# A change to a kernel

A Trainium2 kernel in raw Bass. Each change is traced through the code before it is run; then its result is given, and at the end why.

## The inputs

From the reference program:

~~~python
D_MODEL = 1024
BATCH = 1
SEQ = 256
DEPTH = 2
DEC_BATCH = 1
DEC_SEQ = 32
PAST_LEN = 256
CHUNK = 64
D_RNN = D_MODEL
RNN_BLOCKS = 16
RNN_BW = D_RNN // RNN_BLOCKS
CONV_W = 4
RG_C = 8.0
HEAD_DIM = 64
N_Q_HEADS = D_MODEL // HEAD_DIM
N_KV_HEADS = 2
GQA = N_Q_HEADS // N_KV_HEADS
WINDOW = 128
WIN_CHUNKS = WINDOW // CHUNK
ROPE_THETA = 10000.0
N_EXPERTS = 64
TOP_K = 8
N_GROUPS = 8
TOPK_GROUPS = 4
D_EXPERT = 256
D_SHARED = 256
ROUTED_SCALE = 2.5
MOE_BLOCK = 128
DN_ALPHA = (2 * DEPTH) ** 0.25
DN_BETA = (8 * DEPTH) ** -0.25
LN_EPS = 1e-5
Q_OFF = D_RNN
K_OFF = Q_OFF + N_Q_HEADS * HEAD_DIM
V_OFF = K_OFF + N_KV_HEADS * HEAD_DIM
GR_OFF = V_OFF + N_KV_HEADS * HEAD_DIM
GA_OFF = GR_OFF + D_MODEL
IN_COLS = GA_OFF + D_MODEL
kernel_name = 'hawk_swa_moe_streaming_step'
~~~

The reference program's inputs, by name, type and shape:

~~~text
x_prompt: float32 [1, 256, 1024]
x_sample: float32 [1, 32, 1024]
cache_k: float32 [2, 1, 128, 2, 64]
cache_v: float32 [2, 1, 128, 2, 64]
state_h: float32 [2, 1, 1024]
state_conv: float32 [2, 1, 3, 1024]
w_in: float32 [2, 1024, 4352]
conv_w: float32 [2, 4, 1024]
conv_b: float32 [2, 1024]
w_a: float32 [2, 16, 64, 64]
b_a: float32 [2, 1024]
w_x: float32 [2, 16, 64, 64]
b_x: float32 [2, 1024]
a_param: float32 [2, 1024]
sinks: float32 [2, 16]
w_br_rnn: float32 [2, 1024, 1024]
w_br_attn: float32 [2, 1024, 1024]
w_out: float32 [2, 1024, 1024]
ln1_g: float32 [2, 1024]
ln1_b: float32 [2, 1024]
w_router: float32 [2, 1024, 64]
e_bias: float32 [2, 64]
w1: float32 [2, 64, 1024, 256]
w3: float32 [2, 64, 1024, 256]
w2: float32 [2, 64, 256, 1024]
ws1: float32 [2, 1024, 256]
ws3: float32 [2, 1024, 256]
ws2: float32 [2, 256, 1024]
ln2_g: float32 [2, 1024]
ln2_b: float32 [2, 1024]
~~~

## The kernel

This version passes the check below. Parts that the changes do not touch are left out, as marked.

~~~python
from contextlib import ExitStack
import concourse.bass as bass
from concourse import mybir
F32 = mybir.dt.float32
F32R = mybir.dt.float32r
I32 = mybir.dt.int32
ALU = mybir.AluOpType
ACT = mybir.ActivationFunctionType
AX_X = mybir.AxisListType.X
P = 128
D = 1024
KC = D // P
TP, TS = 256, 32
T = TP + TS
TOK = [(0, 128), (128, 128), (256, 32)]
NT = len(TOK)
HD = 64
# ... lines 18 to 21 left out
NE, TOPK, NG, TOPG = 64, 8, 8, 4
# ... lines 23 to 27 left out
WIN = 128
# ... lines 29 to 35 left out
CAP = 64
SWAP = (0, 1, 5, 6)
FILL = (0, 1, 4, 5, 6, 7, 2, 3)
QUAD = 4
# ... lines 40 to 44 left out
V_CW, V_CB, V_BA, V_BX, V_AP, V_G1, V_B1, V_G2, V_B2, V_H0, V_CS = 0, 4, 5, 6, 7, 8, 9, 10, 11, 12, 13
NV = 16
# ... lines 47 to 51 left out
NCONST = _n
BIG = 1.0e30
MARK = -3.0e38
Z_RNN, Z_K, Z_V, Z_QL, Z_GATE, Z_OUT, Z_FILL1, Z_SH2, Z_FILL2, Z_N = 0, 8, 9, 10, 34, 50, 58, 66, 74, 82
Z_DEEP = 6
Z_HALF = Z_N // 2
Z_FIRST = KC // 2
# ... lines 59 to 63 left out
D_IN, D_KV, D_Q, D_G, D_BR, D_OUT, D_ROUTER = 0, 4, 5, 9, 17, 25, 29
# ... lines 65 to 69 left out
VECTOR_DMAS, CACHED_DMAS = 11, 6
# ... lines 71 to 87 left out
def build(nc, inp, out, depth, alpha):
    with ExitStack() as ctx:
        def sb(name, shape, dt=F32, scope=ctx):
            return scope.enter_context(nc.sbuf_tensor(name, shape, dt))
# ... lines 92 to 96 left out
        ps = ctx.enter_context(nc.psum_tensor("ps", [P, 8, 512], F32))
        cst = sb("cst", [P, NCONST])
        C = {k: cst[:, C_AT[k]:C_AT[k] + w] for k, w in CONSTS.items()}
        ident = C["ident"]
        parts_r = low_place("parts", [P, QUAD * 3 * KC * DE])
        experts = sb("experts", [P, QUAD, 3, KC * DE])
        dense_lo = low_place("dense_lo", [P, RING, KC * 256])
        dense = sb("dense", [P, RING, KC * 256])
        xT = sb("xT", [P, KC, T])
        prm_all = sb("prm_all", [P, depth, NV * KC])
        gperm_all = sb("gperm_all", [P, depth, 2, KC])
        ebias_all = sb("ebias_all", [P, depth, NE])
        sink_all = sb("sink_all", [P, depth, NQ])
        kcT_all = sb("kcT_all", [P, depth, WIN])
        kcS_all = sb("kcS_all", [P, depth, WIN])
        vc_all = sb("vc_all", [P, depth, NKV * HD])
        sinkP = sb("sinkP", [P, depth, KC, 2, 2])
        sinkS = sb("sinkS", [P, depth, 2, 2])
        c8 = sb("c8", [P, 2, depth, KC])
        fold = sb("fold", [P, NE])
        stats_of = sb("stats_of", [P, NT, 2, 6])
        mv = sb("mv", [P, NT, 2])
        gate = sb("gate", [P, NT, NE])
        rank = sb("rank", [P, NT, NE])
        rounds = sb("rounds", [P, 2], I32)
        small = sb("small", [P, 4, depth, KC])
# ... lines 123 to 132 left out
        S = sb("S", [P, 2, 2, 3 * P], scope=s1)
        PTa = sb("PTa", [P, 2, 2, 3 * P], scope=s1)
        kT = sb("kT", [P, T], scope=s1)
        v = sb("v", [P, NT, NKV * HD], scope=s1)
# ... lines 137 to 147 left out
        ga_s = B3f[:, 0:KC * T].rearrange("p (c t) -> p c t", c=KC)
        hT = B2f[:, 0:KC * T].rearrange("p (c t) -> p c t", c=KC)
        mT = B4f[:, 0:KC * T].rearrange("p (c t) -> p c t", c=KC)
        yP = hT
        u_, a_, gx_, gl_ = (f[:, 0:KC * U].rearrange("p (c t) -> p c t", c=KC) for f in (B2f, B2f, B3f, B4f))
        uF, aF, gxF, glF = (f[:, 0:KC * U] for f in (B2f, B2f, B3f, B4f))
# ... lines 154 to 164 stand in the diff
        hidT = sb("hidT", [P, ME, 2 * CAP], scope=s2)
        s2b = ExitStack()
        rt = sb("rt", [P, NT, NE], scope=s2b)
        rt2 = sb("rt2", [P, NT, NE], scope=s2b)
        m8 = sb("m8", [P, NT, NG, 8], scope=s2b)
        gsp = sb("gsp", [P, NT, 12], scope=s2b)
# ... lines 171 to 174 left out
        sel = sb("sel", [P, NT, NE], scope=s2b)
        score = sb("score", [P, NT, NE], scope=s2b)
# ... lines 177 to 180 left out
        yh = sb("yh", [P, 2, D], F32R, scope=s2)
        yl = sb("yl", [P, 2, D], F32R, scope=s2)
        gsl = sb("gsl", [P, 2], scope=s2)
        ffT = sb("ffT", [P, KC, T], scope=s2)
        s2.close()
        lgT = ffT[:, 0, :]
        raw = B1f[:, 0:2 * depth * P].rearrange("p (k l c) -> p k l c", k=2, l=depth)
# ... lines 188 to 193 left out
        kS = experts[:, QUAD // 2:QUAD, :, :].rearrange("p e j x -> p (e j x)")[:, 2 * _w + 3 * _t:2 * _w + 3 * _t + T]
        as_f = lambda x: x.bitcast(F32)
        ident_in = sem("ident_in")
        consts_in = sem("consts_in")
        vectors_in = sem("vectors_in")
        cached_in = sem("cached_in")
        x_in = sem("x_in")
        rows_ready = sem("rows_ready")
        rows_kept = sem("rows_kept")
# ... lines 203 to 212 left out
        w13_in = [sem(f"w13_in{e}") for e in range(QUAD)]
        w2_in = [sem(f"w2_in{e}") for e in range(QUAD)]
        wax_zero = sem("wax_zero")
        wax_in = sem("wax_in")
        z_ready = [sem(f"z_ready{b}") for b in range(2)]
        z_free = [sem(f"z_free{b}") for b in range(2)]
        neg_abs = sem("neg_abs")
        exp_abs = sem("exp_abs")
# ... lines 221 to 260 left out
        tok_act = sem("tok_act")
# ... lines 262 to 266 left out
        xh_ready = sem("xh_ready")
        xl_ready = sem("xl_ready")
# ... lines 269 to 281 left out
        og_ready = sem("og_ready")
# ... lines 283 to 292 left out
        ohT_full = sem("ohT_full")
# ... lines 294 to 299 left out
        def wait_piece_used(eng, L, d):
            kind, at = PIECES[d]
            if d < D_KV:
                i = Z_RNN + 2 * d + 1
# ... lines 304 to 320 left out
            eng.wait_ge(z_ready[i % 2], z_count(L, i) + 1)
        def carry_wait(eng):
            eng.sem_inc(wait_carried[eng.engine], 1)
        @block.sync
        def _(sp):
            sp.dma_start(cst[:, 0:P], inp["consts"][:, 0:P]).then_inc(ident_in, 16)
# ... lines 327 to 333 stand in the diff
                full = slot.rearrange("p (k c) -> p k c", k=KC)
                s = dense_in[d % RING]
                rows = lambda w: w[bass.ds(L, 1)].rearrange("l (k p) c -> p (l k) c", p=P)
                if d >= RING:
                    wait_piece_used(sp, L, d - RING)
                elif L > 0:
                    sp.wait_ge(z_ready[1], Z_FIRST + L * Z_HALF - (Z_N - Z_SH2 - KC) // 2)
                if kind == "router":
                    dst = slot[:, 0:KC * NE].rearrange("p (k c) -> p k c", k=KC)
                    sp.dma_start(dst, rows(inp["w_router"])).then_inc(s, 16)
                elif kind == "s2":
                    dst = slot.rearrange("p (m c) -> p m c", m=ME)
                    sp.dma_start(dst, rows(inp["ws2"])).then_inc(s, 16)
                else:
                    w = {"in": "w_in", "br_rnn": "w_br_rnn", "br_attn": "w_br_attn", "out": "w_out", "s1": "ws1", "s3": "ws3"}[kind]
                    sp.dma_start(full, rows(inp[w])[:, :, at:at + 256]).then_inc(s, 16)
            def load_w13(L, i, es):
                for e in es:
                    at = L * NE + i * QUAD + e
                    for j, w in enumerate(("w1", "w3")):
                        src = inp[w].rearrange("l e (p k) c -> (l e) p (k c)", k=KC)[bass.ds(at, 1)]
                        sp.dma_start(experts[:, e, j, :], src.rearrange("o p x -> p (o x)")).then_inc(w13_in[e], 16)
            def load_w2(L, i, u):
                for e in (2 * u, 2 * u + 1):
                    at = L * NE + i * QUAD + e
                    src = inp["w2"].rearrange("l e (m p) c -> (l e) p m c", p=P)[bass.ds(at, 1)]
                    dst = experts[:, e, 2, :].rearrange("p (m c) -> p m c", m=ME)
                    sp.dma_start(dst, src.rearrange("o p m c -> p (o m) c")).then_inc(w2_in[e], 16)
            done = sp.alloc_register("quads_done")
            sp.reg_mov(done, 0)
# ... lines 364 to 369 stand in the diff
                    if d == EXPERTS_AFTER[0]:
                        sp.wait_ge(w2_done, FREE + q0 * 4)
                    for x, after in enumerate(EXPERTS_AFTER):
                        if d == after:
                            u, part = divmod(x, 3)
                            load_w2(L, 0, u) if part == 2 else load_w13(L, 0, (2 * u + part,))
                sp.wait_ge(rounds_set, L + 1)
                carry_wait(sp)
                nr = sp.value_load(rounds[0:1, 0:1], min_val=1, max_val=MAX_ROUNDS)
                with sp.Fori(1, nr * NQUAD) as t:
                    for u in range(2):
                        sp.wait_ge(w13_done, FREE + (q0 + t) * 2 + (u - 1))
                        load_w13(L, t % NQUAD, (2 * u, 2 * u + 1))
                        sp.wait_ge(w2_done, FREE + (q0 + t) * 4 + (2 * u - 2))
                        load_w2(L, t % NQUAD, u)
                sp.reg_add(done, done, nr * NQUAD)
            yp = out["y_prompt"].rearrange("b (t p) d -> t p (b d)", p=P)
            for t in range(NT - 1):
                sp.wait_ge(y_rows, t + 1)
                sp.dma_start(yp[t], tok[:, t, :]).then_inc(y_stored, 16)
            sp.wait_ge(y_rows, NT)
            sp.dma_start(out["y_sample"].rearrange("b t d -> (b t) d"), tok[0:TS, 2, :]).then_inc(y_stored, 16)
# ... lines 392 to 397 stand in the diff
                pool.dma_start(gperm_all[:, :, j, :], inp[name].rearrange("l (p k) -> p l k", k=KC)).then_inc(cached_in, 16)
            wide = lambda w: w.rearrange("(o l) n -> o l n", o=1).to_broadcast((P, depth, w.shape[1]))
            pool.dma_start(ebias_all[:, :, :], wide(inp["e_bias"])).then_inc(cached_in, 16)
            pool.dma_start(sink_all[:, :, :], wide(inp["sinks"])).then_inc(cached_in, 16)
            for L in range(depth):
                for b in range(2):
                    pool.wait_ge(z_free[b], Z_FIRST + L * Z_HALF)
# ... lines 405 to 408 left out
                for j, w in enumerate(("w_x", "w_a")):
                    src = inp[w][bass.ds(L, 1)].rearrange("l (c g) i o -> g i (l c) o", g=2)
                    for g in range(2):
                        pool.dma_start(wax[g * HD:g * HD + HD, j, :, g * HD:g * HD + HD], src[g]).then_inc(wax_in, 16)
                pool.wait_ge(z_free[Z_V % 2], z_count(L, Z_V) + 1)
# ... lines 414 to 431 left out
            for b in range(2):
                pool.wait_ge(z_ready[b], z_count(depth - 1, Z_SH2 + KC))
            carry_wait(pool)
            for name, dst in (("ln2_g", last_g), ("ln2_b", last_b)):
                pool.dma_start(dst, wide(inp[name])[:, depth - 1, :]).then_inc(affine_in, 16)
        @block.tensor
        def _(pe):
            mm, transpose = nc.tensor.matmul, nc.tensor.transpose
            def bank_of(L, i):
                if Z_DEEP <= i < Z_GATE:
                    pe.wait_ge(z_free[i % 2], z_count(L, i - Z_DEEP) + 1)
                elif i >= Z_GATE:
                    pe.wait_ge(z_free[i % 2], z_count(L, i))
                return ps[:, z_bank(i), :]
            def over_features(bank, d, col, rhs, n):
                w = dense[:, d % RING, :].rearrange("p (k c) -> p k c", k=KC)
                for k in range(KC):
                    last = mm(bank[:, 0:n], w[:, k, col:col + P], rhs(k), start=k == 0, stop=k == KC - 1)
                return last
# ... lines 451 to 465 left out
            def fill_xT(wait):
                wait(0)
                wait(1)
                for c in range(KC):
                    for t, (at, n) in enumerate(TOK[:-1]):
                        transpose(ps[:, FILL[c], at:at + n], tok[0:n, t, c * P:c * P + P], ident[0:n, 0:n])
                at, n = TOK[-1]
                for c in range(KC):
                    transpose(ps[:, FILL[c], at:at + n], tok[0:n, NT - 1, c * P:c * P + P], ident[0:n, 0:n])\
                        .then_inc(z_ready[c % 2], 1)
            def turn_chunk(src, t, c):
                at, n = TOK[t]
                return transpose(ps[0:n, 2 + 2 * t + c // 4, c % 4 * P:c % 4 * P + P], src[:, c, at:at + n], ident)
# ... lines 479 to 484 left out
            def keep_clock(bank, n):
                for _ in range(n):
                    mm(ps[:, bank, :], ident, cst[:, 0:512], start=True, stop=True)
            for s in (w13_done, w2_done, c_full, ohT_full, hid_turned, xg_full):
                pe.sem_inc(s, FREE)
# ... lines 490 to 516 stand in the diff
                piece(L, D_KV)
                over_features(bank_of(L, Z_K), D_KV, 0, xk, T).then_inc(z_ready[Z_K % 2], 1)
                bank = bank_of(L, Z_V)
                w = dense[:, D_KV % RING, :].rearrange("p (k c) -> p k c", k=KC)
                for t, (at, n) in enumerate(TOK):
                    for k in range(KC):
                        last = mm(bank[0:n, t * P:t * P + P], xT[:, k, at:at + n], w[:, k, P:2 * P], start=k == 0, stop=k == KC - 1)
                last.then_inc(z_ready[Z_V % 2], 1)
                pe.wait_ge(wax_in, (L + 1) * 64)
                for c in range(KC):
                    i = z_q(c)
                    over_parts(L, bank_of(L, i), D_Q + c // 2, c % 2 * P, x_hi, x_lo).then_inc(z_ready[i % 2], 1)
                    pe.wait_ge(u_ready, L * KC + c + 1)
                    for j in range(2):
                        i = z_lru(c, j)
                        mm(bank_of(L, i)[:, 0:U], wax[:, j, c, :], u_[:, c, :], start=True, stop=True).then_inc(z_ready[i % 2], 1)
                for b in range(2):
                    pe.wait_ge(z_free[b], z_count(L, Z_GATE))
                def gate_chunks(ms):
                    for m in ms:
                        if m >= KC:
                            over_parts(L, bank_of(L, Z_GATE + m), D_G + m // 2, m % 2 * P, x_hi, x_lo).then_inc(z_ready[m % 2], 1)
# ... lines 539 to 541 left out
                        over_features(bank_of(L, Z_GATE + m), D_G + m // 2, m % 2 * P, xk, T).then_inc(z_ready[m % 2], 1)
                def pair_scores(c):
# ... lines 544 to 547 left out
                    for h in range(2):
                        lo, hi = h * HD, h * HD + HD
# ... lines 550 to 554 left out
                transpose(ps[:, 7, 0:P], kT[:, TP - WIN:TP], ident)
                transpose(ps[0:TS, 7, P:2 * P], kT[:, TP:T], ident).then_inc(out_rows, 1)
                pe.wait_ge(keys_swapped, L + 1)
                for h in range(2):
                    lo, hi = h * HD, h * HD + HD
                    for a in range(2):
                        old, keys = (kcT_all, kT) if h == a else (kcS_all, kS)
# ... lines 562 to 569 left out
                for h in range(2):
                    for a in range(2):
                        p = S[:, 0, h, a * 160:a * 160 + 160]
                        transpose(ps[:, 4 + h, a * P:a * P + P], p[:, 0:WIN], ident)
                        last = transpose(ps[0:TS, 4 + h, (2 + a) * P:(3 + a) * P], p[:, WIN:WIN + TS], ident)
# ... lines 575 to 577 left out
                pe.wait_ge(z_free[Z_V % 2], z_count(L, Z_V) + 1)
# ... lines 579 to 621 left out
                transpose(ps[0:8 * KC, 7, 0:P], st[:, :, :].rearrange("p v c -> p (v c)"), ident).then_inc(out_rows, 1)
# ... lines 623 to 631 left out
                for m in range(KC):
                    ready = (lambda k: pe.wait_ge(m_lo_ready, L * KC + k + 1)) if m == 0 else None
                    over_parts(L, bank_of(L, Z_OUT + m), D_OUT + m // 2, m % 2 * P, m_hi, m_lo, ready).then_inc(z_ready[m % 2], 1)
# ... lines 635 to 640 left out
                for c in range(4, KC):
                    pe.wait_ge(z_free[c % 2], z_count(L, Z_OUT + c) + 1)
# ... lines 643 to 646 left out
                for b in range(2):
                    pe.wait_ge(z_free[b], z_count(L, Z_OUT + KC))
                keep_clock(0, 5)
                pe.wait_ge(tok_act, (2 * L + 1) * NT)
# ... lines 651 to 654 left out
                for k in range(KC):
                    pe.wait_ge(z_free[k % 2], z_count(L, Z_FILL1 + k) + 1)
# ... lines 657 to 676 left out
                def shared_down():
# ... lines 678 to 681 left out
                    for c in range(KC):
# ... lines 683 to 685 left out
                        last.then_inc(z_ready[c % 2], 1)
                    for b in range(2):
                        pe.wait_ge(z_free[b], z_count(L, Z_SH2 + KC))
                def gather(n, added, js=range(4)):
                    pe.wait_ge(oh_ready, n + 1)
                    pe.wait_ge(c_added, FREE + added * KC)
                    for j in js:
                        for k in (2 * j, 2 * j + 1):
                            o = ps[:, SWAP[j], k % 2 * 256:k % 2 * 256 + 256]
                            x = slice(k * P, k * P + P)
                            if k == 0:
                                pe.wait_ge(xh_ready, (L + 1) * NT)
                                pe.wait_ge(xl_ready, (L + 1) * NT)
# ... lines 699 to 790 left out
                if L < depth - 1:
                    pe.wait_ge(tok_act, (2 * L + 2) * NT)
                    pe.wait_ge(tok_dve, 2 * L + 2)
                    fill_xT(lambda c: bank_of(L, Z_FILL2 + c))
        @block.scalar
        def _(act):
            activation = nc.scalar.activation
            act.sem_inc(hidT_ready, FREE)
            def rows_of(w, at, n):
                act.dma_start(raw[at * KC:(at + n) * KC, 0, :, :], w).then_inc(vectors_in, 16)
            rows_of(inp["conv_w"].rearrange("l j (c p) -> (j c) l p", p=P), V_CW, CONV_W)
            for at, name in ((V_CB, "conv_b"), (V_BA, "b_a"), (V_BX, "b_x"), (V_AP, "a_param"), (V_G1, "ln1_g"),
                             (V_B1, "ln1_b"), (V_G2, "ln2_g"), (V_B2, "ln2_b")):
                rows_of(inp[name].rearrange("l (c p) -> c l p", p=P), at, 1)
            rows_of(inp["state_h"].rearrange("l b (c p) -> (b c) l p", p=P), V_H0, 1)
            rows_of(inp["state_conv"].rearrange("l b j (c p) -> (b j c) l p", p=P), V_CS, CONV_W - 1)
            def z_item(L, i):
                act.wait_ge(z_ready[i % 2], z_count(L, i) + 1)
                if Z_K <= i < Z_GATE:
                    act.wait_ge(z_free[i % 2], z_count(L, i))
                return ps[:, z_bank(i), :]
            for c in range(0, KC, 2):
                act.wait_ge(z_ready[0], c // 2 + 1)
                activation(xT[:, c, :], ps[:, FILL[c], 0:T], ACT.Copy).then_inc(z_free[0], 1)
# ... lines 815 to 822 left out
            def norm_rows(L, k):
# ... lines 824 to 828 left out
                for t, (at, n) in enumerate(TOK):
# ... lines 830 to 832 left out
                    for h in range(2) if t < NT - 1 else (1,):
                        last = activation(tok[0:n, t, 512 * h:512 * h + 512], ps[0:n, 2 + 2 * t + h, :], ACT.Identity,
                                          bias=mv[0:n, t, 0:1], scale=mv[0:n, t, 1:2])
                    last.then_inc(tok_act, 1)
            def norm_back(L, g, b, first):
                for c in range(0, KC, 2):
                    act.wait_ge(z_ready[0], z_count(L, first + c) + 1)
                    bank = ps[:, FILL[c], :]
                    activation(xT[:, c, :], bank[:, 0:T], ACT.Identity, bias=prm_all[:, L, b * KC + c:b * KC + c + 1],
                               scale=prm_all[:, L, g * KC + c:g * KC + c + 1]).then_inc(z_free[0], 1)
# ... lines 843 to 851 stand in the diff
                    for b in range(2):
                        act.wait_ge(z_free[b], Z_FIRST - KC // 2 + L * Z_HALF + 2 * h + 2)
# ... lines 854 to 859 stand in the diff
                    activation(B1[:, m, CONV_W - 1:CONV_W - 1 + TP], bank[:, 0:TP], ACT.Copy)
                    activation(B1[:, m, XC - TS:XC], bank[:, TP:T], ACT.Copy).then_inc(z_free[m % 2], 1)
                    act.wait_ge(z_free[m % 2], z_count(L, Z_RNN + m) + 1)
                    act.wait_ge(xc_edges, L + 1)
                    activation(u_[:, m, :], B1[:, m, 0:U], ACT.Identity, bias=prm_all[:, L, V_CB * KC + m:V_CB * KC + m + 1],
                               scale=prm_all[:, L, V_CW * KC + m:V_CW * KC + m + 1]).then_inc(first_tap, 1)
                    if m in (3, 5, 7):
                        high_parts(L, m // 2 + 1)
                def turn_halves(i, c):
                    n = L * (KC + 1) + c + 1
                    act.wait_ge(z_ready[i % 2], z_count(L, i) + 1)
# ... lines 871 to 879 left out
                activation(v[0:TS, 2, :], bank[0:TS, 2 * P:3 * P], ACT.Copy).then_inc(z_free[Z_V % 2], 1)
                act.wait_ge(q_ready, L * (KC + 1) + 1)
                activation(kS[0:HD, :], kT[HD:P, :], ACT.Copy)
                activation(kS[HD:P, :], kT[0:HD, :], ACT.Copy).then_inc(keys_swapped, 1)
                for c in range(KC):
                    turn_halves(z_q(c), c)
                    for j, (dst, b) in enumerate(((gx_, V_BX), (gl_, V_BA))):
                        i = z_lru(c, j)
                        bank = z_item(L, i)
                        activation(dst[:, c, :], bank[:, 0:U], ACT.Sigmoid, bias=prm_all[:, L, b * KC + c:b * KC + c + 1])\
                            .then_inc(z_free[i % 2], 1)
                    if c in (1, 3):
                        high_parts(L, 5 + c // 2)
                def keep_gates(ms):
                    for m in ms:
                        bank = z_item(L, Z_GATE + m)
                        dst = gr_s[:, m, :] if m < KC else ga_s[:, m - KC, :]
                        activation(dst, bank[:, 0:T], ACT.Tanh, scale=0.5).then_inc(z_free[m % 2], 1)
                act.wait_ge(s_max, L * (KC + 1) + 1)
                for h in range(2):
                    for a in range(2):
                        x = 2 * h + a
                        activation(S[:, 0, h, a * 160:a * 160 + 160], ps[:, 2 + h, a * 160:a * 160 + 160], ACT.Exp,
                                   bias=ats[:, 0, 1, x:x + 1], scale=SCALE, accum_out=ats[:, 0, 2, x:x + 1])
                activation(ats[:, 0, 4, :], ats[:, 0, 3, :], ACT.Exp).then_inc(s_exp, 1)
                act.wait_ge(gxu, L + 1)
                for b in range(2):
                    act.wait_ge(z_free[b], z_count(L, Z_GATE))
                act.wait_ge(decay_set, 1)
                for c in range(KC):
                    activation(a_[:, c, :], gl_[:, c, :], ACT.Exp, scale=c8[:, 0, L, c:c + 1]).then_inc(act_own, 1)
# ... lines 911 to 926 left out
                def exponentials(c):
                    w = c % 2
                    act.wait_ge(s_max, L * (KC + 1) + c + 2)
                    for b, (lo, hi) in enumerate(((0, TP), (TP, TP + P))):
                        for h in range(2):
                            x = 2 * b + h
                            activation(S[:, w, h, lo:hi], S[:, w, h, lo:hi], ACT.Exp, bias=ats[:, w, 1, x:x + 1],
                                       scale=SCALE, accum_out=ats[:, w, 2, x:x + 1])
                    activation(ats[:, w, 4, :], ats[:, w, 3, :], ACT.Exp).then_inc(s_exp, 1)
# ... lines 936 to 965 left out
                norm_rows(L, 0)
                norm_back(L, V_G1, V_B1, Z_FILL1)
                def keep_high(t):
                    n = TOK[t][1]
                    activation(xh[0:n, t, :].rearrange("p (k f) -> p f k", k=KC),
# ... lines 971 to 977 stand in the diff
                activation(score[:, 0:2, :], ps[:, 2, 0:2 * NE].rearrange("p (t e) -> p t e", t=2), ACT.Sigmoid)
                activation(score[0:TS, 2, :], ps[0:TS, 2, 2 * NE:3 * NE], ACT.Sigmoid).then_inc(score_ready, 1)
                keep_high(2)
                act.wait_ge(kv_stored, (L + 1) * 64)
                act.wait_ge(sh_ready, L * 2 + 1)
# ... lines 983 to 1035 left out
                if L < depth - 1:
                    high_parts(L + 1, 0)
                norm_rows(L, 1)
                if L < depth - 1:
                    norm_back(L, V_G2, V_B2, Z_FILL2)
        @block.vector
        def _(dve):
            V = nc.vector
            steps = [0]
            def link(ins, plain=False):
                steps[0] += 1
                ins.then_inc(own, 1)
                dve.wait_ge(own, steps[0])
                if plain:
                    carry_wait(dve)
            def z_item(L, i):
                dve.wait_ge(z_ready[i % 2], z_count(L, i) + 1)
                if Z_K <= i < Z_GATE:
                    dve.wait_ge(z_free[i % 2], z_count(L, i))
                return ps[:, z_bank(i), :]
            for s in (hid_ready, yl_ready, ohT_ready, c_added):
                dve.sem_inc(s, FREE)
# ... lines 1058 to 1076 stand in the diff
                link(V.reciprocal(s2_, s2_))
                link(V.tensor_tensor(s_, e, s2_, ALU.mult))
                link(V.tensor_tensor(s2_, s_, s_, ALU.mult))
                link(V.tensor_scalar(p_, s2_, 1.0 / 17, 1.0 / 15, ALU.mult, ALU.add))
                for k in (13, 11, 9, 7, 5, 3, 1):
                    link(V.tensor_tensor(p_, p_, s2_, ALU.mult))
                    link(V.tensor_scalar(p_, p_, 1.0 / k, None, ALU.add))
                link(V.scalar_tensor_tensor(p_, p_, 2.0, s_, ALU.mult, ALU.mult))
                link(V.tensor_scalar(s_, ap, -1.0, 0.0, ALU.mult, ALU.max))
                link(V.tensor_tensor(p_, p_, s_, ALU.add))
                V.tensor_scalar(c8[:, 0, :, :], p_, -RG_C, None, ALU.mult)
                V.tensor_scalar(c8[:, 1, :, :], p_, RG_C, None, ALU.mult).then_inc(decay_set, 1)
            def sink_tables():
                dve.wait_ge(cached_in, CACHED_DMAS * 16)
                for l in range(depth):
# ... lines 1092 to 1095 left out
                for l in range(depth):
# ... lines 1097 to 1112 left out
            def stats(L, k, eps, second_halves=False):
# ... lines 1114 to 1119 left out
                def moments(t, n):
# ... lines 1121 to 1126 left out
                    V.tensor_scalar(mv[0:n, t, 1:2], mv[0:n, t, 1:2], eps, None, ALU.add).then_inc(var_ready, 1)
                def deviation(t, n):
                    dve.wait_ge(dev_ready, (2 * L + k) * NT + (t + 1))
                    stat(V.reciprocal(mv[0:n, t, 1:2], mv[0:n, t, 1:2]))
                    V.scalar_tensor_tensor(mv[0:n, t, 0:1], mv[0:n, t, 0:1], -1.0, mv[0:n, t, 1:2], ALU.mult, ALU.mult)\
# ... lines 1132 to 1139 left out
                V.tensor_scalar(tok[0:n, t, 0:512], ps[0:n, 2 + 2 * t, :], mv[0:n, t, 1:2], mv[0:n, t, 0:1],
                                ALU.mult, ALU.add).then_inc(tok_dve, 1)
            def norm_back(L, g, b, first):
                for c in range(1, KC, 2):
                    dve.wait_ge(z_ready[1], z_count(L, first + c) + 1)
                    bank = ps[:, FILL[c], :]
                    V.tensor_scalar(xT[:, c, :], bank[:, 0:T], prm_all[:, L, g * KC + c:g * KC + c + 1],
                                    prm_all[:, L, b * KC + c:b * KC + c + 1], ALU.mult, ALU.add).then_inc(z_free[1], 1)
# ... lines 1148 to 1150 left out
            for L in range(depth):
                for b in range(2):
                    dve.wait_ge(z_free[b], Z_FIRST + L * Z_HALF)
                prm = prm_all[:, L, :]
                for h in range(2):
                    c = slice(h * 4, h * 4 + 4)
                    dve.wait_ge(x_hi_ready, 2 * L + h + 1)
# ... lines 1158 to 1163 stand in the diff
                for c in range(KC):
                    dve.wait_ge(first_tap, L * KC + c + 1)
                    w = lambda j: prm[:, (V_CW + j) * KC + c:(V_CW + j) * KC + c + 1]
                    for j in range(1, CONV_W):
                        last = V.scalar_tensor_tensor(u_[:, c, :], B1[:, c, j:j + U], w(j), u_[:, c, :], ALU.mult, ALU.add)
                        if j < CONV_W - 1:
# ... lines 1170 to 1175 left out
                for c in range(-1, KC):
# ... lines 1177 to 1181 left out
                    V.tensor_tensor(dst, bank[:, 0:T], C["cos"], ALU.mult).then_inc(z_free[i % 2], 1)
                    link(V.tensor_tensor(rot[:, c % 2, :], rot[:, c % 2, :], C["sin"], ALU.mult))
                    dve.wait_ge(z_free[i % 2], z_count(L, i) + 1)
# ... lines 1185 to 1194 left out
                def soften(w, sinks, n):
                    m, nm, dif = ats[:, w, 0, :], ats[:, w, 1, :], ats[:, w, 3, :]
                    link(V.scalar_tensor_tensor(m, m, SCALE, sinks, ALU.mult, ALU.max))
                    link(V.tensor_scalar(nm, m, -1.0, None, ALU.mult))
                    V.tensor_tensor(dif, sinks, nm, ALU.add).then_inc(s_max, 1)
                def normalise(w, parts, n):
                    dve.wait_ge(s_exp, n)
                    den, rd = ats[:, w, 2, :], ats[:, w, 0, :]
                    link(V.tensor_tensor(den, den, ats[:, w, 4, :], ALU.add))
                    link(V.reciprocal(rd, den))
                    for x, s in enumerate(parts):
                        last = V.tensor_scalar(s, s, rd[:, x:x + 1], None, ALU.mult)
# ... lines 1207 to 1214 left out
                for b in range(2):
                    dve.wait_ge(z_free[b], z_count(L, Z_GATE))
                V.tensor_tensor(gxF, gxF, uF, ALU.mult).then_inc(gxu, 1)
                normalise(0, [S[:, 0, h, a * 160:a * 160 + 160] for h in range(2) for a in range(2)], n)
                for c in range(0, KC, 2):
                    dve.wait_ge(a_and_t, L * KC + c + 2)
                    link(V.tensor_tensor(tmp[:, :, :], a_[:, c:c + 2, :], a_[:, c:c + 2, :], ALU.mult))
                    V.scalar_tensor_tensor(gl_[:, c:c + 2, :], tmp[:, :, :], 1.0, gl_[:, c:c + 2, :], ALU.add, ALU.mult)\
# ... lines 1223 to 1240 left out
                link(V.tensor_tensor(gxF, gxF, glF, ALU.mult))
                h0 = prm[:, V_H0 * KC:V_H0 * KC + KC].rearrange("p (c o) -> p c o", o=1)
                link(V.tensor_copy(gx_[:, :, US - 1:US], h0))
                V.tensor_tensor_scan(glF, aF, gxF, 0.0, ALU.mult, ALU.add).then_inc(h_scan, 1)
# ... lines 1245 to 1274 left out
                dve.wait_ge(z_free[0], z_count(L, Z_OUT))
                dve.wait_ge(z_free[1], z_count(L, Z_OUT))
# ... lines 1277 to 1279 left out
                for j in range(KC // 2):
                    for m in (2 * j, 2 * j + 1):
                        dve.wait_ge(br_rnn_ready, L * KC + m + 1)
                        V.scalar_tensor_tensor(gr_s[:, m, :], gr_s[:, m, :], 1.0, ps[:, 2 + m % 2, 0:T], ALU.add, ALU.mult)
                    low_parts(L, F_BR + 2 * j + 2)
                    for m in (2 * j, 2 * j + 1):
                        dve.wait_ge(br_ready, L * KC + m + 1)
                        link(V.scalar_tensor_tensor(ga_s[:, m, :], ga_s[:, m, :], 1.0, ps[:, 4 + m % 2, 0:T], ALU.add, ALU.mult))
                        V.tensor_tensor(mT[:, m, :], gr_s[:, m, :], ga_s[:, m, :], ALU.add).then_inc(br_used, 1)
# ... lines 1289 to 1292 left out
                for m in range(KC):
                    bank = z_item(L, Z_OUT + m)
                    V.scalar_tensor_tensor(yP[:, m, :], xT[:, m, :], 2.0 * alpha, bank[:, 0:T], ALU.mult, ALU.add)\
                        .then_inc(z_free[m % 2], 1)
                    if m == 1 or m == 3:
                        low_parts(L, F_BR + 10 + m // 2)
                    if m == 5:
                        for t in range(NT):
                            half_moments(L, 0, t, 0, t + 1)
                stats(L, 0, 4.0 * LN_EPS, second_halves=True)
# ... lines 1303 to 1309 stand in the diff
                    low = xl[:, t, :] if t < NT - 1 else xh[TS:2 * TS, t, :]
                    V.tensor_tensor(low.rearrange("p (k f) -> p f k", k=KC),
# ... lines 1312 to 1321 stand in the diff
                dve.wait_ge(score_ready, L + 1)
                link(V.tensor_tensor(rt[:, :, :], score[:, :, :], b3(ebias_all[:, L, :], NE), ALU.add), plain=True)
                for t in range(NT):
                    for g in range(NG):
                        last = V.max(m8[:, t, g, :], rt[:, t, g * EPG:(g + 1) * EPG])
                link(last)
                link(V.tensor_tensor(gsp[:, :, 0:NG], m8[:, :, :, 0], m8[:, :, :, 1], ALU.add), plain=True)
# ... lines 1329 to 1338 left out
                link(V.tensor_tensor(r4(rt[:, :, :]), r4(rt[:, :, :]), gb, ALU.mult))
                link(V.tensor_scalar(gm[:, :, :], gm[:, :, :], BIG, -BIG, ALU.mult, ALU.add))
                link(V.tensor_tensor(r4(rt[:, :, :]), r4(rt[:, :, :]), gb, ALU.add), plain=True)
# ... lines 1342 to 1348 left out
                valid = C["valid"].rearrange("p (t o) -> p t o", o=1)
                V.tensor_tensor(sel[:, :, :], rt2[:, :, :], valid.to_broadcast((P, NT, NE)), ALU.mult).then_inc(sel_ready, 1)
                dve.wait_ge(sel_ready, L + 1)
                link(V.tensor_tensor(gate[:, :, :], score[:, :, :], sel[:, :, :], ALU.mult))
                link(V.tensor_reduce(rs[:, 0:NT], gate[:, :, :], AX_X, ALU.add))
                link(V.tensor_tensor(rs[:, 0:NT], rs[:, 0:NT], C["blank"], ALU.add))
# ... lines 1355 to 1361 stand in the diff
                link(V.tensor_scalar(rank[:, :, :], rank[:, :, :], -1.0, None, ALU.add))
                link(V.tensor_copy(rank[TS:2 * TS, NT - 1, :], rank[0:TS, NT - 1, :]))
                def one_hot(n, i):
                    dve.wait_ge(xg_full, FREE + n * 4)
                    shape = (P, NT, QUAD, CAP)
                    a = C["iota"].rearrange("p (o e s) -> p o e s", o=1, e=QUAD).to_broadcast(shape)
                    b = rank[:, :, bass.ds(i * QUAD, QUAD)].rearrange("p t (e o) -> p t e o", o=1).to_broadcast(shape)
                    V.tensor_tensor(oh[:, :, :].rearrange("p t (e s) -> p t e s", e=QUAD), a, b, ALU.is_equal)\
                        .then_inc(oh_ready, 1)
                def gated(n, i):
                    dve.wait_ge(oh_ready, n + 1)
                    dve.wait_ge(ohT_full, FREE + n * 2)
                    shape = (P, NT, QUAD, CAP)
                    a = oh[:, :, :].bitcast(F32).rearrange("p t (e s) -> p t e s", e=QUAD)
                    b = gate[:, :, bass.ds(i * QUAD, QUAD)].rearrange("p t (e o) -> p t e o", o=1).to_broadcast(shape)
                    V.tensor_tensor(og[:, :, :].rearrange("p t (e s) -> p t e s", e=QUAD), a, b, ALU.mult).then_inc(og_ready, 1)
                def hidden(n, u):
                    p = n * 2 + u
                    dve.wait_ge(silu_done, p + 1)
                    V.tensor_tensor(hid[:, :], ps[:, 2, DE:2 * DE], hid[:, :], ALU.mult).then_inc(hid_ready, 1)
                def keep_turned(n, u):
                    dve.wait_ge(ohT_full, FREE + n * 2 + (u + 1))
                    V.tensor_reduce(gsl[:, u:u + 1], ps[:, 7, 0:T], AX_X, ALU.add)
                    V.tensor_scalar(ohT[:, u, :], ps[:, 7, 0:T], 0.0, None, ALU.is_gt).then_inc(ohT_ready, 1)
                def low_part(n, u):
                    p = n * 2 + u
                    for b in range(2):
                        dve.wait_ge(yh_ready, p * 2 + (b + 1))
                        x = slice(512 * b, 512 * b + 512)
                        V.scalar_tensor_tensor(yl[:, u, x], ps[:, 3 + b, :], gsl[:, u:u + 1], yh[:, u, x].bitcast(F32),
                                               ALU.mult, ALU.subtract).then_inc(yl_ready, 1)
                def add_output(n):
                    dve.wait_ge(c_added, FREE + n * KC)
                    for c in range(KC):
                        dve.wait_ge(c_full, FREE + n * KC + (c + 1))
                        V.tensor_tensor(ffT[:, c, :], ps[:, SWAP[c % len(SWAP)], 0:T], ffT[:, c, :], ALU.add).then_inc(c_added, 1)
                def quad(n, i, first=False, last=False, hidden0=True):
                    if hidden0:
                        hidden(n, 0)
                    if not first:
# ... lines 1402 to 1411 left out
                def meanwhile():
                    link(V.tensor_reduce(rs[:, 4:5], ps[:, 3, NT * NE:(NT + 1) * NE], AX_X, ALU.max))
                    link(V.tensor_scalar(rt[:, 0, 0:MAX_ROUNDS - 1], C["thr"], rs[:, 4:5], None, ALU.is_lt))
                    link(V.tensor_reduce(rs[:, 5:6], rt[:, 0, 0:MAX_ROUNDS - 1], AX_X, ALU.add))
                    V.tensor_scalar(rounds[:, 0:1], rs[:, 5:6], 1.0, None, ALU.add).then_inc(rounds_set, 1)
                    dve.wait_ge(rounds_set, L + 1)
                    dve.wait_ge(sh_ready, L * 2 + 2)
                    for m in range(ME):
                        dve.wait_ge(sh_silu, L * ME + m + 1)
                        V.tensor_tensor(hs[:, m, :], ps[:, 6 + m, 0:T], hs[:, m, :], ALU.mult).then_inc(sh_hid, 1)
                    hidden(q, 0)
                    for c in range(KC):
                        bank = z_item(L, Z_SH2 + c)
                        V.scalar_tensor_tensor(ffT[:, c, :], xT[:, c, :], alpha, bank[:, 0:T], ALU.mult, ALU.add)\
                            .then_inc(z_free[c % 2], 1)
                    for b in range(2):
# ... lines 1428 to 1433 stand in the diff
                    quad(q, 0, first=True, hidden0=not first)
                    with dve.Fori(1, NQUAD - 1) as i:
                        quad(q + i, i)
                    quad(q + (NQUAD - 1), NQUAD - 1, last=True)
                    add_output(q + (NQUAD - 1))
                    V.tensor_scalar(rank[:, :, :], rank[:, :, :], -float(CAP), None, ALU.add).then_inc(next_round, NQUAD)
# ... lines 1440 to 1442 left out
                round_of(q, first=True)
# ... lines 1444 to 1450 left out
                if L < depth - 1:
                    low_parts(L + 1, 0)
                if L < depth - 1:
                    norm_back(L, V_G2, V_B2, Z_FILL2)
            dve.wait_ge(affine_in, 32)
            for t, (at, n) in enumerate(TOK):
                dve.wait_ge(tok_act, (2 * depth - 1) * NT + (t + 1))
                if t == NT - 1:
                    dve.wait_ge(tok_dve, 2 * depth)
                link(V.tensor_tensor(tok[0:n, t, :], tok[0:n, t, :], last_g[0:n, :], ALU.mult))
                V.tensor_tensor(tok[0:n, t, :], tok[0:n, t, :], last_b[0:n, :], ALU.add).then_inc(y_rows, 1)
def _constants():
    import numpy as np
    f = np.float32
    c = np.zeros((P, NCONST), f)
    put = lambda k, x: c.__setitem__((slice(None), slice(C_AT[k], C_AT[k] + CONSTS[k])), x)
    row, col = np.arange(P)[:, None], np.arange(P)[None, :]
    put("ident", row == col)
# ... lines 1469 to 1474 left out
    half = HD // 2
# ... lines 1476 to 1479 left out
    put("sin", np.where(row % HD < half, 1.0, -1.0) * np.sin(ang))
    put("iota", np.arange(QUAD * CAP)[None, :] % CAP)
    put("pads", np.array([[4e30, 3e30, 2e30, 1e30]]))
    put("thr", CAP * np.arange(1, MAX_ROUNDS)[None, :])
# ... lines 1484 to 1487 left out
def kernel(**inputs):
# ... lines 1489 to 1492 left out
    arrays["consts"] = _constants()
    depth = arrays["w_in"].shape[0]
    nc = bacc.Bacc("TRN2", target_bir_lowering=False, num_devices=1)
    inp = {k: nc.dram_tensor("in_" + k, a.shape, mybir.dt.from_np(a.dtype), kind="ExternalInput").ap() for k, a in arrays.items()}
# ... lines 1497 to 1504 left out
~~~

## The check

Each version is built for the chip and then run in the instruction-level simulator with its race detector on. The run must end, and the outputs must be finite and agree with the reference within bounds. A version can fail by a data race, a semaphore race, a deadlock, NaN or inf, wrong values, a read of memory that it has not written, or a refusal by the build. The simulator fills memory that was never written with NaN and refuses most reads of bytes that still belong to an earlier tile.

## Change 1, to the kernel above

~~~diff
--- before.py
+++ after.py
@@ -154,11 +154,11 @@
         s2 = ExitStack()
         xh = sb("xh", [P, NT, D], F32R, scope=s2)
         xl = sb("xl", [P, NT - 1, D], F32R, scope=s2)
+        oh = sb("oh", [P, NT, QUAD * CAP], F32R, scope=s2)
         s2a = ExitStack()
         tok = sb("tok", [P, NT, D], scope=s2a)
         s2a.close()
         xg = sb("xg", [P, KC, QUAD * CAP], scope=s2)
-        oh = sb("oh", [P, NT, QUAD * CAP], F32R, scope=s2)
         ohT = sb("ohT", [P, 2, T], F32R, scope=s2)
         og = sb("og", [P, NT, QUAD * CAP], scope=s2)
         hid = sb("hid", [P, DE], scope=s2)
@@ -327,7 +327,6 @@
             xp = inp["x_prompt"].rearrange("b (t p) d -> p (b t) d", p=P)
             sp.dma_start(tok[:, 0:2, :], xp).then_inc(x_in, 16)
             sp.dma_start(tok[0:TS, 2, :], inp["x_sample"].rearrange("b t d -> (b t) d")).then_inc(x_in, 16)
-            sp.dma_start(cst[:, P:NCONST], inp["consts"][:, P:NCONST]).then_inc(consts_in, 16)
             def load_piece(L, d):
                 kind, at = PIECES[d]
                 slot = dense[:, d % RING, :]
@@ -364,6 +363,8 @@
             for L in range(depth):
                 for d in range(RING):
                     load_piece(L, d)
+                    if L == 0 and d == 0:
+                        sp.dma_start(cst[:, P:NCONST], inp["consts"][:, P:NCONST]).then_inc(consts_in, 16)
                 q0 = sp.snap(done)
                 for d in range(RING, ND):
                     load_piece(L, d)
@@ -392,6 +393,7 @@
             sp.wait_ge(y_stored, NT * 16)
         @block.gpsimd
         def _(pool):
+            pool.wait_ge(x_in, 32)
             pool.dma_start(raw[:, 1, :, :], inp["cache_k"].rearrange("l b t g d -> (b t) l (g d)")).then_inc(cached_in, 16)
             pool.dma_start(vc_all[:, :, :], inp["cache_v"].rearrange("l b t g d -> (b t) l (g d)")).then_inc(cached_in, 16)
             for j, name in enumerate(("ln1_g", "ln1_b")):
@@ -490,27 +492,29 @@
             pe.wait_ge(ident_in, 16)
             pe.wait_ge(x_in, 32)
             fill_xT(lambda c: None)
-            pe.wait_ge(vectors_in, VECTOR_DMAS * 16)
-            pe.wait_ge(cached_in, CACHED_DMAS * 16)
-            for b in range(2):
-                pe.wait_ge(z_free[b], Z_FIRST)
-            for l in range(depth):
-                transpose(ps[:, 6, l * P:l * P + P], raw[:, 0, l, :], ident)
-                last = transpose(ps[:, 7, l * P:l * P + P], raw[:, 1, l, :], ident)
-            last.then_inc(rows_ready, 1)
-            pe.wait_ge(consts_in, 16)
+            def turn_tables():
+                pe.wait_ge(vectors_in, VECTOR_DMAS * 16)
+                pe.wait_ge(cached_in, CACHED_DMAS * 16)
+                for l in range(depth):
+                    transpose(ps[:, 6, l * P:l * P + P], raw[:, 0, l, :], ident)
+                    last = transpose(ps[:, 7, l * P:l * P + P], raw[:, 1, l, :], ident)
+                last.then_inc(rows_ready, 1)
+                pe.wait_ge(consts_in, 16)
             done = pe.alloc_register("quads_done")
             rounds_reg = pe.alloc_register("rounds")
             pe.reg_mov(done, 0)
             for L in range(depth):
                 xk = lambda k: xT[:, k, :]
-                for b in range(2):
-                    pe.wait_ge(z_free[b], Z_FIRST + L * Z_HALF)
+                def xk_filled(k):
+                    pe.wait_ge(z_free[k % 2], Z_FIRST + L * Z_HALF - KC // 2 + k // 2 + 1)
+                    return xT[:, k, :]
                 for m in range(KC):
                     if m == 0:
                         piece(L, D_IN)
                     if m < 2:
-                        over_features(bank_of(L, Z_RNN + m), D_IN, m % 2 * P, xk, T).then_inc(z_ready[m % 2], 1)
+                        over_features(bank_of(L, Z_RNN + m), D_IN, m % 2 * P, xk if m else xk_filled, T).then_inc(z_ready[m % 2], 1)
+                        if L == 0 and m == 1:
+                            turn_tables()
                         continue
                     ready = (lambda k: pe.wait_ge(x_lo_ready, 2 * L + k // 4 + 1)) if m == 2 else None
                     over_parts(L, bank_of(L, Z_RNN + m), D_IN + m // 2, m % 2 * P, x_hi, x_lo, ready).then_inc(z_ready[m % 2], 1)
@@ -843,9 +847,6 @@
             done = act.alloc_register("quads_done")
             rounds_reg = act.alloc_register("rounds")
             act.reg_mov(done, 0)
-            act.wait_ge(neg_abs, 1)
-            activation(small[:, 0, :, :], small[:, 0, :, :], ACT.Exp).then_inc(exp_abs, 1)
-            act.wait_ge(rows_kept, 4)
             for L in range(depth):
                 for h in range(2):
                     c = slice(h * 4, h * 4 + 4)
@@ -854,6 +855,9 @@
                     activation(x_hi[:, c, :], xT[:, c, :], ACT.Copy).then_inc(x_hi_ready, 1)
                 if L == 0:
                     high_parts(0, 0)
+                    act.wait_ge(neg_abs, 1)
+                    activation(small[:, 0, :, :], small[:, 0, :, :], ACT.Exp).then_inc(exp_abs, 1)
+                    act.wait_ge(rows_kept, 4)
                 high_parts(L, 1)
                 for m in range(KC):
                     bank = z_item(L, Z_RNN + m)
@@ -971,7 +975,7 @@
                                tok[0:n, t, :].rearrange("p (f k) -> p f k", k=KC), ACT.Copy).then_inc(xh_ready, 1)
                 act.wait_ge(tok_act, (2 * L + 1) * NT)
                 act.wait_ge(tok_dve, 2 * L + 1)
-                keep_high(0)
+                act.wait_ge(xh_ready, L * NT + 1)
                 keep_high(1)
                 act.wait_ge(logits, L + 1)
                 act.wait_ge(score_clear, L + 1)
@@ -1058,19 +1062,20 @@
             for c in range(1, KC, 2):
                 dve.wait_ge(z_ready[1], c // 2 + 1)
                 V.tensor_copy(xT[:, c, :], ps[:, FILL[c], 0:T]).then_inc(z_free[1], 1)
-            dve.wait_ge(rows_ready, 1)
-            V.tensor_copy(prm_all[:, :, :], ps[:, 6, 0:depth * P].rearrange("p (l c) -> p l c", l=depth)).then_inc(rows_kept, 1)
-            V.tensor_copy(kcT_all[:, :, :], ps[:, 7, 0:depth * P].rearrange("p (l c) -> p l c", l=depth)).then_inc(rows_kept, 1)
-            for g in range(2):
-                V.tensor_copy(kcS_all[g * HD:g * HD + HD, :, :],
-                              ps[(1 - g) * HD:(2 - g) * HD, 7, 0:depth * P].rearrange("p (l c) -> p l c", l=depth)).then_inc(rows_kept, 1)
-            dve.wait_ge(rows_kept, 4)
-            dve.wait_ge(consts_in, 16)
-            V.tensor_tensor(fold[:, :], ident[:, 0:NE], ident[:, NE:2 * NE], ALU.add)
             ap = prm_all[:, :, V_AP * KC:V_AP * KC + KC]
             e, s_, s2_, p_ = (small[:, j, :, :] for j in range(4))
-            link(V.tensor_scalar(e, ap, -1.0, None, ALU.mult))
-            V.tensor_tensor(e, e, ap, ALU.min).then_inc(neg_abs, 1)
+            def keep_tables():
+                dve.wait_ge(rows_ready, 1)
+                V.tensor_copy(prm_all[:, :, :], ps[:, 6, 0:depth * P].rearrange("p (l c) -> p l c", l=depth)).then_inc(rows_kept, 1)
+                V.tensor_copy(kcT_all[:, :, :], ps[:, 7, 0:depth * P].rearrange("p (l c) -> p l c", l=depth)).then_inc(rows_kept, 1)
+                for g in range(2):
+                    V.tensor_copy(kcS_all[g * HD:g * HD + HD, :, :],
+                                  ps[(1 - g) * HD:(2 - g) * HD, 7, 0:depth * P].rearrange("p (l c) -> p l c", l=depth)).then_inc(rows_kept, 1)
+                dve.wait_ge(rows_kept, 4)
+                link(V.tensor_scalar(e, ap, -1.0, None, ALU.mult))
+                V.tensor_tensor(e, e, ap, ALU.min).then_inc(neg_abs, 1)
+                dve.wait_ge(consts_in, 16)
+                V.tensor_tensor(fold[:, :], ident[:, 0:NE], ident[:, NE:2 * NE], ALU.add)
             def decay_rates():
                 dve.wait_ge(exp_abs, 1)
                 link(V.tensor_scalar(s2_, e, 2.0, None, ALU.add))
@@ -1158,6 +1163,7 @@
                     V.tensor_tensor(x_lo[:, c, :], xT[:, c, :], as_f(x_hi[:, c, :]), ALU.subtract).then_inc(x_lo_ready, 1)
                 if L == 0:
                     low_parts(0, 0)
+                    keep_tables()
                 V.memset(B1[:, :, 0:CONV_W - 1], 0.0)
                 cs = prm[:, V_CS * KC:(V_CS + CONV_W - 1) * KC].rearrange("p (j c) -> p c j", c=KC)
                 V.tensor_copy(B1[:, :, CONV_W - 1 + TP:US + CONV_W - 1], cs).then_inc(xc_edges, 1)
@@ -1303,7 +1309,6 @@
                 dve.wait_ge(kv_stored, (L + 1) * 64)
                 V.memset(score[:, 2, :], 0.0).then_inc(score_clear, 1)
                 V.memset(xh[2 * TS:P, NT - 1, :].bitcast(F32), 0.0)
-                norm_back(L, V_G1, V_B1, Z_FILL1)
                 def keep_low(t):
                     n = TOK[t][1]
                     dve.wait_ge(xh_ready, L * NT + t + 1)
@@ -1312,10 +1317,13 @@
                                     tok[0:n, t, :].rearrange("p (f k) -> p f k", k=KC),
                                     xh[0:n, t, :].bitcast(F32).rearrange("p (k f) -> p f k", k=KC), ALU.subtract)\
                         .then_inc(xl_ready, 1)
+                dve.wait_ge(tok_act, 2 * L * NT + 1)
+                V.tensor_copy(xh[:, 0, :].rearrange("p (k f) -> p f k", k=KC),
+                              tok[:, 0, :].rearrange("p (f k) -> p f k", k=KC)).then_inc(xh_ready, 1)
                 keep_low(0)
+                norm_back(L, V_G1, V_B1, Z_FILL1)
                 dve.wait_ge(logits_T, L + 1)
                 V.tensor_copy(lgT, ps[:, 0, 0:T]).then_inc(logits_kept, 1)
-                keep_low(1)
                 b3 = lambda x, k: x.rearrange("p (o k) -> p o k", o=1).to_broadcast((P, NT, k))
                 V.tensor_copy(gsp[:, :, 8:12], b3(C["pads"], 4))
                 V.tensor_copy(tr[:, :, 4:8], b3(C["pads"], 4))
@@ -1355,7 +1363,7 @@
                 link(V.reciprocal(rs[:, 0:NT], rs[:, 0:NT]))
                 rb = rs[:, 0:NT].rearrange("p (t o) -> p t o", o=1).to_broadcast((P, NT, NE))
                 V.scalar_tensor_tensor(gate[:, :, :], gate[:, :, :], ROUTED_SCALE, rb, ALU.mult, ALU.mult).then_inc(gate_ready, 1)
-                keep_low(2)
+                keep_low(1)
                 dve.wait_ge(ranks, L + 1)
                 link(V.scalar_tensor_tensor(rank[:, :, :], ps[:, 3, 0:NT * NE].rearrange("p (t e) -> p t e", t=NT), 1.0,
                                             sel[:, :, :], ALU.add, ALU.mult))
@@ -1428,6 +1436,8 @@
                         dve.wait_ge(z_free[b], z_count(L, Z_SH2 + KC))
                 def round_of(q, first=False):
                     one_hot(q, 0)
+                    if first:
+                        keep_low(2)
                     gated(q, 0)
                     if first:
                         meanwhile()
~~~

### Trace

**Step 1. Hunks.**
- H1: `oh` is allocated before `tok` in scope `s2`.
- H2, H3: the `consts` DMA moves after `load_piece(0, 0)`.
- H4: the `pool` queue first waits `x_in` 32.
- H5: PE's table transposes become `turn_tables()`, run after m = 1 of layer 0. The all-chunk `z_free` waits become per-k waits in `xk_filled`.
- H6, H7: ACT's `neg_abs`/`exp_abs`/`rows_kept` block moves behind `high_parts(0, 0)`.
- H8, H12, H13: `xh` row 0 is made by DVE. `keep_low(0)` precedes `norm_back`.
- H9, H10: DVE's table copies become `keep_tables()`, after `low_parts(0, 0)`.
- H11, H14, H15: `norm_back` moves down; `keep_low(1)` goes to the gate stage; `keep_low(2)` goes between `one_hot` and `gated`.

**Step 2. Layout after H1.** `tok` is 3·1024·4 = 12288 B, `xg` 8192, `oh` 3072, `ohT` 2304, `og` 3072. Before, `tok` lay over `xg`, `oh` and the first 1024 B of `ohT`. Now it lies over `xg`, `ohT` (total 10496) and the first 1792 B of `og`. `oh` is clear of it. The sum of `s2` is unchanged. Does any of the three get written while `tok` is live?
- `og`: `gated(q, 0)` is issued on DVE after `keep_low(2)`, the last `tok` read in DVE program order.
- ACT's reads of `tok` end with `keep_high(2)`, whose `xh_ready` increment `keep_low(2)` awaits (`L * NT + 3`).
- PE's fill reads end before DVE's `norm_back` passes c = 7, since PE completes in order.
- `xg`: the gather awaits `xl_ready` at `(L + 1) * NT`, so every `keep_low` precedes it.
- `ohT`: written in `keep_turned`, later on DVE.

At the layer's end `norm_rows(L, 1)` writes `tok` after the outputs that used `og` and `ohT` were added into `ffT`.

**Step 3. `tok` against scope `s1`.** `tok` also moved up 3072 B over whatever `s1` puts there. The `s1` list is partly left out (lines 123 to 132, 137 to 147), so a clash with `raw` in `B1f`, or with a buffer still being stored, cannot be computed from the printed lines. This remains an open risk.

**Step 4. Per-k waits.** Wait value: `Z_FIRST + L*41 - 4 + k//2 + 1`.
- L = 0: k = 0, 1 wait 1; k = 4 waits 3; k = 7 waits 4.
- L = 1: k = 0 waits 42, k = 7 waits 45. After 74 items each parity holds 4 + 37 = 41, so 42 is the first fill copy.

Even chunks come only from ACT and odd ones only from DVE, each in order; no foreign increment meets the wait. The wait is emitted inside `rhs(k)`, before its `mm`. By m = 1 all eight chunks have been awaited.

Which bank does m = 0 write while later chunks are still being copied? `z_bank` is left out. Chunk 0 occupies `FILL[0]` = bank 0, and k = 0 awaits its copy. If `z_bank(0)` is 0, nothing overlaps; m = 1 starts after every copy.

**Step 5. `turn_tables` banks.** Banks 6 and 7 are `FILL[4]` and `FILL[5]`, freed by the k = 4, 5 waits of m = 0. Does PE write 6 or 7 again before `keep_tables` reads them? Items 0 to 5 carry no wait in `bank_of`. Items 6 onward wait for releases by ACT, which itself waits `rows_kept` 4 first. For items 2 to 5 the map is unseen.

**Step 6. `raw` now lives longer.** `raw` is in `B1f`, read by PE after m = 1. First writers of `B1`: ACT's `activation(B1[:, m, ...])`, behind `rows_kept` 4, and DVE's `V.memset(B1...)` and `V.tensor_copy(B1...)`, behind `rows_ready` in `keep_tables`. All follow the transposes. `x_hi` and `x_lo` are now written before that read; their location is left out. `as_f(x_hi)` shows a rounded type, while `B1f` feeds fp32 views, but this is no proof.

**Step 7. Startup deadlock?**
- PE m = 0 needs fill copies and piece 0.
- ACT makes `x_hi`, then `high_parts(0, 0)`, then waits `neg_abs`.
- DVE awaits `x_hi_ready`, writes `x_lo`, runs `low_parts(0, 0)`, then awaits `rows_ready`.
- `rows_ready` needs `vectors_in` 11·16 (ACT's own early DMAs) and `cached_in` 6·16.
- `pool` needs only `x_in` = 2·16.
- `consts_in` follows `load_piece(0, 0)`, which has no wait because d < RING and L = 0.

The chain has no cycle. The call of `decay_rates()` is left out. It must come after `keep_tables`; lines 1148 to 1150 are three lines, as many as PE's and ACT's register setup, so a call there is unlikely.

**Step 8. Tables on DVE.** `fold` now follows `neg_abs` without a link. Its operands: `consts_in` 16 is awaited, and `ident` arrived before the fills. The neighbour after it is the `B1` memset, which shares no bytes with it. `prm_all` reads come after `rows_kept` 4. Does ACT lose the constants? No printed ACT line reads `cst`.

**Step 9. DVE's `xh` row 0.** `dve.wait_ge(tok_act, 2 * L * NT + 1)` is 1 or 7. `norm_rows(L, 0)` increments once per t, and for t = 0 ACT writes both halves, so row 0 is whole. The copy is SBUF to SBUF with F32R output, as `x_lo` already is on DVE. The count reaches L·3 + 1; ACT awaits that value before `keep_high(1)`, so two incrementing engines are ordered. `keep_low(0)` awaits it too, which covers the same-engine read-after-write the Trainium skill's VectorE page says the DRAIN does not make safe.

Do `xh[0]` or `xl[0]` land on live `s1` bytes? DVE has passed `stats(L, 0)` over all t, hence PE's turns, and `kv_stored`. The memset of `xh` stood at this point already.

**Step 10. `norm_back` moved down.** PE's fill needs `tok_act` 3 and `tok_dve`, both earlier than this point. ACT reaches `xh_ready` after its own `norm_back`; DVE needs nothing from ACT beyond row 0 of `tok`. No cycle.

**Step 11. `keep_low(1)` and `keep_low(2)`.** ACT's `keep_high(1)` and `keep_high(2)` depend on `logits` and `score_clear`, both before these points. The gather awaits three `xl_ready`, incremented by DVE alone. PE's wait for `oh_ready` comes before that, and DVE issues `one_hot` without needing `xl`. For `keep_low(2)` both SBUF inputs start at partition 0, so the VectorE page's quadrant hang does not arise.

**Step 12. Weighing.** No failure follows from the printed lines. The riskiest new access is `gated` writing `og` over `tok`'s tail, closed by `keep_low(2)` standing before `gated(q, 0)`. Next is `raw` read late, closed by `act.wait_ge(rows_kept, 4)` and `dve.wait_ge(rows_ready, 1)`. The residue is unseen placement: `s1` under the shifted `tok`, `z_bank(0)`, and `x_hi`. A fault there would most likely show as a data race. The forecast is a pass.

Verdict before the run: it passes the check (chance of passing: 74 in 100).

### Result

The version failed with a data race.

~~~text
RaceCondition: Single-core race (core 0)
WRITE(og) without proper synchronization with prior op READ(tok) which is DVE instruction #423, but this WRITE is only synchronized with DVE instructions through #422.
Prior Instruction I-9360 : DVE TensorTensor wait:S[xh_ready]>=3 out=[dt.float32r@xh_set+100352:[[3072, 32], [1, 128], [128, 8]]] in=[dt.float32@tok_set+2048:[[3072, 32], [1, 1024]], dt.float32@xh_set+2048:[[3072, 32], [1, 128], [128, 8]]] op=AluOpType.subtract  update:S[xl_ready]++1
Current Instruction I-9369 : DVE TensorTensor wait:S[ohT_full]>=R[DVE_tmp_9366] out=[dt.float32@og_set:[[768, 128], [1, 768]]] in=[dt.float32@oh_set:[[768, 128], [1, 768]], dt.float32@gate_set:[[192, 128], [64, 3], [1, 4], [0, 64]]] op=AluOpType.mult  update:S[og_ready]++1
~~~

## Trying a fix

The message says that I-9369, the `og` write in `gated(q, 0)`, is ordered after DVE instructions only through #422, while #423, I-9360, still reads `tok`. I-9360 is `keep_low(2)`: it waits `xh_ready` >= 3, covers 32 partitions and increments `xl_ready`. Moving `oh` before `tok` laid `tok`'s 12288 B over `xg` and `ohT` (10496 B) and the first 1792 B of `og`. The moved `keep_low(2)` now stands directly before `gated`, whose waits on `oh_ready` and `ohT_full` cover nothing of that read; issue order on DVE is no completion. The repair must supply a completion wait between the two. `keep_low(2)` brings `xl_ready` to `(L + 1) * NT`, so that count serves. Placed in the `first` branch, it also covers the later `ohT` writes and keeps `keep_low(2)` behind `one_hot`.

~~~diff
--- before.py
+++ after.py
@@ -1439,4 +1439,5 @@
                     if first:
                         keep_low(2)
+                        dve.wait_ge(xl_ready, (L + 1) * NT)
                     gated(q, 0)
                     if first:
~~~

Only the three `keep_low` calls of a layer increment `xl_ready` on DVE, so 3 and then 6 mean that the last `tok` read is complete before `og` is written. The producer stands before the wait and needs only `xh_ready` from ACT, so no cycle arises. No count or space changes. The remaining risk is a second race hidden behind this one, through the shifted `tok` in the second normalisation or in layer 1; a pass is likelier. Chance of passing: 82 in 100.

The patched version passed the check.

The pass confirms that the race is gone and that no second one hid behind it; the patched version was not run on a chip. The added wait cures the fault: it waits on exactly the read at issue, keeps the whole change, and gives up only DVE's freedom to start `gated(q, 0)` while the subtract finishes. Putting `keep_low(2)` before `one_hot(q, 0)` is another place to mend, since `gated` awaits `oh_ready`; it was not run.

## Why change 1 failed

The rule comes from the message: issue order on DVE does not order a write after an earlier read. In the earlier kernel `og` began at 13568, past `tok`, and `link(...)` waits on later DVE instructions followed `keep_low(2)`. Whether a chip would be harmed is unclear: the Trainium skill's VectorE page measures stale same-engine reads after writes, and this is a write after a read.

The trace in hindsight. Step 2 went wrong. It computed the 1792 B overlap correctly, then closed it with "`gated(q, 0)` is issued on DVE after `keep_low(2)`, the last `tok` read in DVE program order". Issue order was taken as completion order. The `ohT` bullet, "later on DVE", gives the same insufficient reason; there the `link` waits in `meanwhile()`, which runs after `gated(q, 0)` and before the first `quad`, supply the order. Listing the waits between the read and the overwrite would have shown the gap: `oh_ready` is raised by the instruction before the read, and `ohT_full` by PE. The kernel's `link`, which waits on `own` after single DVE instructions, showed that order there is bought with semaphores.

Step 11 visited the same move and checked ACT's dependencies, the gather, PE's wait order and the quadrants, but not the overwrite of `tok`. Step 12 named this very access as the riskiest and repeated the false closure. Step 9 had even applied the same-engine caution to a read after a write, without carrying it to step 2. Step 1 also labels fifteen hunks where the diff has fourteen. Step 11 also says that `keep_high(1)` depends on `logits` and `score_clear`, but on ACT it stands before both waits, behind those on `tok_act`, `tok_dve` and `xh_ready`; only `keep_high(2)` follows them. This has no part in the failure.

To carry over. When a change moves a buffer onto another's bytes and moves the last read of the old one, compute the overlap, then find an explicit drain, or a semaphore wait that the read's own completion (or a later DVE compute instruction's) must meet, before the overwrite. For DVE, program order did not satisfy this check.
